# A change to a kernel

A Trainium2 kernel in Tile. Each change is traced through the code before it is run; then its result is given, and at the end why.

## The reference

~~~python
import math
import jax, jax.numpy as jnp
from jax import lax
import numpy as np
D_MODEL = 1024
BATCH = 1
SEQ = 1024
DEPTH = 1
CHUNK = 64
Q_BLOCK = 128
SB_HEADS = 8
SB_HEAD_DIM = 64
SB_WIDTH = SB_HEADS * SB_HEAD_DIM
DA_HEADS = 4
DA_HEAD_DIM = 64
DA_V_DIM = 2 * DA_HEAD_DIM
DA_QK_WIDTH = DA_HEADS * 2 * DA_HEAD_DIM
DA_V_WIDTH = DA_HEADS * DA_V_DIM
D_FF = 2816
N_SUB = 3
EPS = 1e-6
NEG = -1e30
IN_SIZES = (SB_WIDTH, SB_WIDTH, SB_WIDTH, DA_QK_WIDTH, DA_QK_WIDTH, DA_V_WIDTH, D_MODEL, D_MODEL)
IN_WIDTH = sum(IN_SIZES)
IN_SPLITS = tuple(int(v) for v in np.cumsum(IN_SIZES)[:-1])
kernel_name = "hybrid_stickbreak_diffattn_macaron_block"
def rms_norm(x, g):
    x32 = x.astype(jnp.float32)
    y = x32 * lax.rsqrt(jnp.mean(x32 * x32, axis=-1, keepdims=True) + EPS)
    return (y * g.astype(jnp.float32)).astype(x.dtype)
def swiglu(u, w_gate, w_up, w_down):
    return (jax.nn.silu(u @ w_gate) * (u @ w_up)) @ w_down
def to_blocks(t):
    b, h, s, d = t.shape
    return t.reshape(b, h, s // Q_BLOCK, Q_BLOCK, d).transpose(2, 0, 1, 3, 4)
def from_blocks(t):
    nb, b, h, qb, d = t.shape
    return t.transpose(1, 2, 0, 3, 4).reshape(b, h, nb * qb, d)
def stick_breaking_attention(q, k, v):
    s_len = q.shape[2]
    scale = 1.0 / math.sqrt(q.shape[-1])
    spos = jnp.arange(s_len)
    tpos = spos.reshape(s_len // Q_BLOCK, Q_BLOCK)
    def block(args):
        qi, ti = args
        z = jnp.einsum('bhqd,bhkd->bhqk', qi, k).astype(jnp.float32) * scale
        before = spos[None, :] < ti[:, None]
        log_fail = jnp.where(before, jax.nn.log_sigmoid(-z), 0.0)
        later = lax.cumsum(log_fail, axis=3, reverse=True) - log_fail
        w = jnp.where(before, jnp.exp(jax.nn.log_sigmoid(z) + later), 0.0)
        return jnp.einsum('bhqk,bhkd->bhqd', w.astype(v.dtype), v)
    return from_blocks(lax.map(block, (to_blocks(q), tpos)))
def differential_attention(q1, q2, k1, k2, v, lam):
    s_len = q1.shape[2]
    n_heads = q1.shape[1]
    scale = 1.0 / math.sqrt(q1.shape[-1])
    slopes = jnp.asarray(2.0 ** (-8.0 * (np.arange(n_heads) + 1) / n_heads), dtype=jnp.float32)
    spos = jnp.arange(s_len)
    tpos = spos.reshape(s_len // Q_BLOCK, Q_BLOCK)
    def block(args):
        qi1, qi2, ti = args
        allowed = (spos[None, :] // CHUNK) <= (ti[:, None] // CHUNK)
        dist = jnp.abs(ti[:, None] - spos[None, :]).astype(jnp.float32)
        bias = -slopes[:, None, None] * dist
        s1 = jnp.einsum('bhqd,bhkd->bhqk', qi1, k1).astype(jnp.float32) * scale + bias
        s2 = jnp.einsum('bhqd,bhkd->bhqk', qi2, k2).astype(jnp.float32) * scale + bias
        p = (jax.nn.softmax(jnp.where(allowed, s1, NEG), axis=-1)
             - lam * jax.nn.softmax(jnp.where(allowed, s2, NEG), axis=-1))
        return jnp.einsum('bhqk,bhkd->bhqd', p.astype(v.dtype), v)
    return from_blocks(lax.map(block, (to_blocks(q1), to_blocks(q2), tpos)))
def token_mixer(u, w_in, lq1, lk1, lq2, lk2, subln, w_branch_sb, w_branch_da, w_out, lambda_init):
    b, s, _ = u.shape
    proj = u @ w_in
    qa, ka, va, qd, kd, vd, ga, gd = jnp.split(proj, IN_SPLITS, axis=-1)
    def heads(t, h):
        return t.reshape(b, s, h, -1).transpose(0, 2, 1, 3)
    ya = stick_breaking_attention(heads(qa, SB_HEADS), heads(ka, SB_HEADS), heads(va, SB_HEADS))
    ya = ya.transpose(0, 2, 1, 3).reshape(b, s, SB_WIDTH)
    qd = qd.reshape(b, s, DA_HEADS, 2, DA_HEAD_DIM).transpose(0, 2, 3, 1, 4)
    kd = kd.reshape(b, s, DA_HEADS, 2, DA_HEAD_DIM).transpose(0, 2, 3, 1, 4)
    f32 = jnp.float32
    lam = (jnp.exp(jnp.sum(lq1.astype(f32) * lk1.astype(f32)))
           - jnp.exp(jnp.sum(lq2.astype(f32) * lk2.astype(f32))) + lambda_init)
    yd = differential_attention(qd[:, :, 0], qd[:, :, 1], kd[:, :, 0], kd[:, :, 1],
                                heads(vd, DA_HEADS), lam)
    yd = rms_norm(yd, subln) * (1.0 - lambda_init)
    yd = yd.transpose(0, 2, 1, 3).reshape(b, s, DA_V_WIDTH)
    merged = jax.nn.sigmoid(ga) * (ya @ w_branch_sb) + jax.nn.sigmoid(gd) * (yd @ w_branch_da)
    return merged @ w_out
def setup_inputs(seed: int = 0) -> dict:
    key = jax.random.key(seed)
    ks = jax.random.split(key, 24)
    f32 = jnp.float32
    def dense(k, shape, fan_in):
        return jax.random.normal(k, shape, f32) * fan_in ** -0.5
    L, D, F = DEPTH, D_MODEL, D_FF
    return {
        "x": jax.random.normal(ks[0], (BATCH, SEQ, D), f32),
        "c": jax.random.normal(ks[1], (BATCH, D), f32),
        "w_ada": dense(ks[2], (L, D, N_SUB * 3 * D), D),
        "b_ada": 0.01 * jax.random.normal(ks[3], (L, N_SUB * 3 * D), f32),
        "norm_pre": 1.0 + 0.05 * jax.random.normal(ks[4], (L, N_SUB, D), f32),
        "norm_post": 1.0 + 0.05 * jax.random.normal(ks[5], (L, N_SUB, D), f32),
        "ffn1_w_gate": dense(ks[6], (L, D, F), D),
        "ffn1_w_up": dense(ks[7], (L, D, F), D),
        "ffn1_w_down": dense(ks[8], (L, F, D), F),
        "w_in": dense(ks[9], (L, D, IN_WIDTH), D),
        "da_lambda_q1": 0.1 * jax.random.normal(ks[10], (L, DA_HEAD_DIM), f32),
        "da_lambda_k1": 0.1 * jax.random.normal(ks[11], (L, DA_HEAD_DIM), f32),
        "da_lambda_q2": 0.1 * jax.random.normal(ks[12], (L, DA_HEAD_DIM), f32),
        "da_lambda_k2": 0.1 * jax.random.normal(ks[13], (L, DA_HEAD_DIM), f32),
        "da_subln": 1.0 + 0.05 * jax.random.normal(ks[14], (L, DA_V_DIM), f32),
        "w_branch_sb": dense(ks[15], (L, SB_WIDTH, D), SB_WIDTH),
        "w_branch_da": dense(ks[16], (L, DA_V_WIDTH, D), DA_V_WIDTH),
        "w_out": dense(ks[17], (L, D, D), D),
        "ffn2_w_gate": dense(ks[18], (L, D, F), D),
        "ffn2_w_up": dense(ks[19], (L, D, F), D),
        "ffn2_w_down": dense(ks[20], (L, F, D), F),
    }
def reference(x, c, w_ada, b_ada, norm_pre, norm_post, ffn1_w_gate, ffn1_w_up, ffn1_w_down,
              w_in, da_lambda_q1, da_lambda_k1, da_lambda_q2, da_lambda_k2, da_subln,
              w_branch_sb, w_branch_da, w_out, ffn2_w_gate, ffn2_w_up, ffn2_w_down):
    b = x.shape[0]
    h = x
    for l in range(DEPTH):
        lambda_init = 0.8 - 0.6 * math.exp(-0.3 * l)
        mod = (jax.nn.silu(c) @ w_ada[l] + b_ada[l]).reshape(b, N_SUB, 3, D_MODEL)
        def sublayer(h, i, fn, resid_w):
            shift = mod[:, i, 0, None, :]
            scale = mod[:, i, 1, None, :]
            gate = mod[:, i, 2, None, :]
            u = rms_norm(h, norm_pre[l, i]) * (1.0 + scale) + shift
            return h + resid_w * gate * rms_norm(fn(u), norm_post[l, i])
        h = sublayer(h, 0, lambda u: swiglu(u, ffn1_w_gate[l], ffn1_w_up[l], ffn1_w_down[l]), 0.5)
        h = sublayer(h, 1, lambda u: token_mixer(u, w_in[l], da_lambda_q1[l], da_lambda_k1[l],
                                                 da_lambda_q2[l], da_lambda_k2[l], da_subln[l],
                                                 w_branch_sb[l], w_branch_da[l], w_out[l],
                                                 lambda_init), 1.0)
        h = sublayer(h, 2, lambda u: swiglu(u, ffn2_w_gate[l], ffn2_w_up[l], ffn2_w_down[l]), 0.5)
    return h
_drawn_inputs = setup_inputs
def setup_inputs(seed=0):
    import zlib
    import numpy as np
    out = dict(_drawn_inputs(seed))
    spreads = {}
    factors = {'b_ada': 3.752,
     'da_lambda_q1': 198.08,
     'da_subln': 3.326,
     'da_lambda_q2': 40.2,
     'da_lambda_k2': 8.0}
    for name, (base, spread) in spreads.items():
        noise = np.random.default_rng([zlib.crc32(name.encode()), seed]).standard_normal(out[name].shape)
        drawn = base * np.exp(spread * noise) if base else spread * noise
        out[name] = __import__('jax').numpy.asarray(drawn.astype(out[name].dtype))
    for name, factor in factors.items():
        out[name] = (out[name] * factor).astype(out[name].dtype)
    return out
~~~

## The kernel

This version passes the check below. Parts that the changes do not touch are left out, as marked.

~~~python
import math
from contextlib import ExitStack
import numpy as np
import concourse.bacc as bacc
import concourse.bass as bass
import concourse.tile as tile
from concourse import mybir
from concourse.bass_utils import run_bass_kernel_spmd
from concourse.masks import make_identity
F32 = mybir.dt.float32
F32R = mybir.dt.float32r
BF16 = mybir.dt.bfloat16
AF = mybir.ActivationFunctionType
ALU = mybir.AluOpType
PSUM = bass.MemoryType.PSUM
DRAM = bass.MemoryType.DRAM
P = 128
D = 1024
S = 1024
NK = D // P
NT = S // P
HALF = 512
DFF = 2816
NFF = DFF // P
EPS = 1e-6
NEG = -1e30
DA_HEADS = 4
HD = 64
LAMBDA_INIT = 0.8 - 0.6 * math.exp(-0.3 * 0)
NPAIR = NFF // 2
ROWS = 4
QT = 13
NFIRST = 3
STEPS = ((6, 8, 10), (0, 3, 6, 9), (1, 3, 5, 7), (2, 6, 9), (2, 5, 8), (4, 6, 8))
STG = 6
SB = 6
EXP_LN_TABLE = 6
SCALE = 1.0 / math.sqrt(HD)
def build(ctx, tc, A, out):
    nc = tc.nc
    V, ACT, PE, POOL, SP = nc.vector, nc.scalar, nc.tensor, nc.gpsimd, nc.sync
    const = ctx.enter_context(tc.tile_pool(name="const", bufs=1))
    dram = ctx.enter_context(tc.tile_pool(name="dram", bufs=1, space=DRAM))
    upool = ctx.enter_context(tc.tile_pool(name="upool", bufs=1))
    wpool = ctx.enter_context(tc.tile_pool(name="wpool", bufs=1))
    extra = {}
# ... lines 47 to 54 stand in the diff
    eps, lnb, warm = (few[:, n:n + 1] for n in range(3))
    V.memset(eps, EPS)
    V.memset(lnb, -32.0 * math.log(2.0))
    h_dram = [dram.tile([NT, P, D], F32, name=f"h_dram{i}") for i in range(2)]
    def bank_bufs(tag):
        return {"bufs": 6} if tag == "pa" else {}
    c_dram = dram.tile([1, D], F32, name="c_dram")
    def mod_sum(w, c, col, add, scale=1.0):
        return V.tensor_tensor_reduce(out=w, in0=w, in1=c, scale=scale, scalar=add, op0=ALU.mult, op1=ALU.add, accum_out=col)
    def mod_col(mp, j, c, add, scale=None):
        t = const.tile([P, NK], F32, name=f"modcol{j}")
        for k in range(NK):
            w = mp.tile([P, D], F32, name="wada", tag="row", bufs=ROWS - 1)
            SP.dma_start(w, A["wada"][j * NK + k])
            mod_sum(w, c, t[:, k:k + 1], add[:, k:k + 1], 1.0 if scale is None else scale[:, k:k + 1])
            yield
        return t
    def pre_cols(i):
        return badaT[:, (3 * i + 1) * NK:(3 * i + 2) * NK], npreT[:, i * NK:(i + 1) * NK]
    def post_cols(i):
        return badaT[:, (3 * i + 2) * NK:(3 * i + 3) * NK], npostT[:, i * NK:(i + 1) * NK]
    def prepare_pre(i):
        add, scale = pre_cols(i)
        return V.scalar_tensor_tensor(add, add, 1.0, scale, ALU.add, ALU.mult)
    def prepare_cols():
        for i in range(3):
            if i > 0:
                prepare_pre(i)
            add, scale = post_cols(i)
            V.tensor_scalar_mul(scale, scale, 1.0 if i == 1 else 0.5)
            V.tensor_mul(add, add, scale)
    def silu_c(mp):
        c = mp.tile([P, D], F32, name="csil", tag="csil")
        SP.dma_start(c, c_dram.broadcast_to([P, D]))
        return c
    def mods(mp, i, c):
        b = yield from mod_col(mp, 3 * i, c, badaT[:, 3 * i * NK:(3 * i + 1) * NK])
        a = yield from mod_col(mp, 3 * i + 1, c, *pre_cols(i))
        ab[i] = a, b
    def mod_gate(mp, i, c):
        g = yield from mod_col(mp, 3 * i + 2, c, *post_cols(i))
        row = dram.tile([1, D], F32, name=f"g_dram{i}")
        SP.dma_start(row.rearrange("o (k p) -> p (o k)", p=P), g)
        gates[i] = row.broadcast_to([P, D])
    ab, gates = {}, {}
    after = []
    started = []
    made = []
    def split(src, pool=None, tag="ws", bufs=4, eng=V):
        raw = wpool.tile([P, D], F32, name="raw", tag="raw", bufs=2)
        SP.dma_start(raw, src)
        h = (pool or wpool).tile([P, D], F32R, name="wsH", tag=tag + "H", bufs=bufs)
        l = (pool or wpool).tile([P, D], F32R, name="wsL", tag=tag + "L", bufs=bufs)
        made[:] = ACT.copy(h, raw).ins, eng.tensor_sub(l, raw, h.bitcast(F32)).ins
        return h, l
    def rstd_of(src, parts=1):
        junk = mpool.tile([P, D + 64], BF16, name="junk", tag="junk", bufs=1)
        ss = mpool.tile([P, 2], F32, name="ss", tag="ss", bufs=4)
        w = D // parts
        for n in range(parts):
            ACT.activation(junk[:, n * w:(n + 1) * w], src[:, n * w:(n + 1) * w], AF.Square, scale=1.0 / 32.0, accum_out=ss[:, n:n + 1])
        if parts == 2:
            V.tensor_add(ss[:, 0:1], ss[:, 0:1], ss[:, 1:2])
        sq = mpool.tile([P, 1], F32, name="sq", tag="sq", bufs=4)
        ACT.activation(sq, ss[:, 0:1], AF.Sqrt, bias=eps)
        r = mpool.tile([P, 1], F32, name="rs", tag="rs", bufs=4)
        V.reciprocal(r, sq)
# ... lines 122 to 132 left out
    def modulate(mp, ps, k, half, ab, mtag="u32", bufs=3, eng=V):
        a, b = ab
        u32 = mp.tile([P, HALF], F32, name="u32", tag=mtag, bufs=bufs)
        ACT.activation(u32, ps, AF.Identity, bias=b[:, k:k + 1], scale=a[:, k:k + 1])
# ... lines 137 to 140 left out
    def transposed(psum, hn, k, half, tag):
        ps = psum.tile([P, HALF], F32, name="tps", tag=tag, **bank_bufs(tag))
        for q in range(4):
            PE.transpose(ps[:, q * P:(q + 1) * P], hn[4 * half + q][:, k * P:(k + 1) * P], ident)
        return ps
    def transpose_half(mp, psum, hn, half, ab, ks=range(NK), tag="gu", **kw):
# ... lines 147 to 149 left out
    def mm3(ps, pairs):
        n = len(pairs)
        for i, ((aH, aL), (bH, bL)) in enumerate(pairs):
            PE.matmul(ps, aH, bH, start=i == 0, stop=False)
            PE.matmul(ps, aH, bL, start=False, stop=False)
            PE.matmul(ps, aL, bH, start=False, stop=i == n - 1)
# ... lines 156 to 158 left out
    def rstds(pool, srcs):
        n = len(srcs)
        ss = pool.tile([P, 4], F32, name="ss4", tag="ss4", bufs=2)
        for j, src in enumerate(srcs):
            junk = mpool.tile([P, D + 64], BF16, name="junk", tag="junk", bufs=1)
            ACT.activation(junk[:, :D], src, AF.Square, scale=1.0 / 32.0, accum_out=ss[:, j:j + 1])
            yield
        sq = pool.tile([P, 4], F32, name="sq4", tag="sq4", bufs=2)
        ACT.activation(sq[:, :n], ss[:, :n], AF.Sqrt, bias=eps)
        r = pool.tile([P, 4], F32, name="rs4", tag="rs4", bufs=2)
        V.reciprocal(r[:, :n], sq[:, :n])
        return r
    def post_norm_tile(y, g, res, dst, parts=1, tail=False):
        r = rstd_of(y, parts)
        cuts = [slice(0, HALF), slice(HALF, D)] if tail else [slice(0, D)]
        for c in cuts:
            V.scalar_tensor_tensor(y[:, c], y[:, c], r, g[:, c], ALU.mult, ALU.mult)
        for c in cuts:
            V.tensor_add(y[:, c], y[:, c], res[:, c])
            SP.dma_start(dst[:, c], y[:, c])
    def halves(pool, src, tag, bufs, w=HALF, eng=V):
# ... lines 180 to 183 left out
        ACT.copy(h, src)
# ... lines 185 to 188 left out
    def half1_blocks(pools, fp, psum, hn, abi, tag, taken=None):
# ... lines 190 to 197 left out
        def tile(n):
            return fp.tile([P, HALF], F32, name=n, tag="q", bufs=QT)
        def put(n, j, t):
            h, l = TB[n]
            h, l = h[j], l[j]
            ACT.copy(h, t)
            V.tensor_sub(l, t, h.bitcast(F32))
        def block(n, k, half, scale, bias, tag):
            t = tile(n)
            ACT.activation(t, transposed(psum, hn, k, half, tag), AF.Identity, bias=bias, scale=scale)
            return t
        b22, t2, early = [], [], set()
        for j in range(4):
            t1 = block("t1", j, 0, a[:, j:j + 1], 0.0, "pa")
            b22.append(block("b22", j + 4, 1, a[:, j + 4:j + 5], b[:, j + 4:j + 5], tag))
            t2.append(tile("t2"))
# ... lines 214 to 216 left out
            if j in kept:
                V.tensor_sub(t2[j], kept.pop(j), t2[j])
                early.add(j)
# ... lines 220 to 239 left out
    def product(ps, w, bs, first, blocks=range(4)):
        H, L = w
        for k in blocks:
            ks = slice(k * P, (k + 1) * P)
            bH, bL = bs(k)
            PE.matmul(ps, H[:, ks], bH, start=first and k == 0, stop=False, skip_group_check=not first)
            PE.matmul(ps, H[:, ks], bL, start=False, stop=False, skip_group_check=not first)
            PE.matmul(ps, L[:, ks], bH, start=False, stop=k == 3, skip_group_check=not first)
    class Matrix:
# ... lines 249 to 254 left out
        def raw_halves(self, src, raw, **kw):
            if raw is None:
                raw = wpool.tile([P, 2, HALF], F32, name="raw", tag="raw", bufs=2)
                SP.dma_start(raw, src)
            self.r1 = raw
            return halves(wpool, raw.rearrange("p a b -> p (a b)"), "ws", 4, D, **kw)
        def sums(self, late, again, tag="s"):
            r1 = self.r1
            if again:
                pool, t = (wpool, "raw") if tag == "s" else (late, "r0")
                r1 = pool.tile([P, 2, HALF], F32, name="raw", tag=t, bufs=2)
                SP.dma_start(r1, self.src[:, 0:2])
            r2 = self.r2 = self.fp.tile([P, 2, HALF], F32, name="raw2", tag="raw2", bufs=2)
            SP.dma_start(r2, self.src[:, 2:4])
# ... lines 269 to 274 left out
            for j, n in ((1, "S1"), (0, "S2")):
                h, l = H[:, j * HALF:(j + 1) * HALF], L[:, j * HALF:(j + 1) * HALF]
                ACT.copy(h, s21[:, j])
# ... lines 278 to 315 left out
        def copy11(self):
            self.c11 = self.q()
            return ACT.copy(self.c11, self.bank)
# ... lines 319 to 328 left out
        def p6(self):
            product(self.bank, self.w["S2"], block_of("T2"), False)
            self.c12 = self.q()
            ACT.copy(self.c12, self.bank)
        def p5(self):
# ... lines 334 to 336 left out
            self.copied = ACT.copy(self.c22, self.b)
# ... lines 338 to 362 left out
    def rest_first(late, ms, done):
        for i, m in enumerate(ms[:2]):
# ... lines 365 to 367 left out
            if i:
                ms[2].sums(late, True)
            m.p3()
            m.p7()
        for m in ms[:2]:
            m.p4()
        ms[2].sums34()
        ms[2].last()
        for i in range(2, len(ms)):
            m, nxt = ms[i], ms[i + 1] if i + 1 < len(ms) else None
# ... lines 378 to 390 left out
        done(len(ms) - 1)
# ... lines 392 to 404 left out
    def store_queue(c):
        return POOL if c == NPAIR - 1 else SP
# ... lines 407 to 410 left out
    def down_sums(fp, late, src, c, hd):
        r1 = wpool.tile([P, 2, HALF], F32, name="raw", tag="raw", bufs=2)
        SP.dma_start(r1, src[:, 0:2])
        r2 = fp.tile([P, 2, HALF], F32, name="raw2", tag="raw2", bufs=2)
        SP.dma_start(r2, src[:, 2:4])
# ... lines 416 to 423 left out
    def ffn(wg, wu, wd, start, pending, steps_fn, per_pair, steps2_fn, i, res_src, dst):
        hd = {}
        with tc.tile_pool(name="ffa", bufs=1, side="left", reuse_waits="tile") as fp, \
                tc.tile_pool(name="ffa_ps", bufs=1, space=PSUM, reuse_waits="tile") as psum:
# ... lines 428 to 434 left out
            with tc.tile_pool(name="fft", bufs=1, side="left", reuse_waits="tile") as tp, ExitStack() as more:
# ... lines 436 to 441 left out
                with tc.tile_pool(name="ffs", bufs=1, side="left", reuse_waits="tile") as sp:
# ... lines 443 to 446 left out
                pools.append(more.enter_context(tc.tile_pool(name="fft2", bufs=1, side="left", reuse_waits="tile")))
# ... lines 448 to 454 left out
                with tc.tile_pool(name="late", bufs=1, side="right", reuse_waits="tile") as late:
# ... lines 456 to 482 left out
        with tc.tile_pool(name="ffb0", bufs=1, side="left", reuse_waits="tile") as np_, \
                tc.tile_pool(name="ffb", bufs=1, side="left", reuse_waits="tile") as fp, \
                tc.tile_pool(name="nrm", bufs=1, side="left", reuse_waits="tile") as nrm, \
                tc.tile_pool(name="ffb_ps", bufs=4, space=PSUM, reuse_waits="tile") as psum:
# ... lines 487 to 495 left out
            def raw(n, c, cols=slice(0, HALF)):
                t = fp.tile([P, HALF], F32, name="stg", tag="stg", bufs=STG)[:, cols]
                loads.append(SP.dma_start(t, (A[wd][c][:, B[n]] if n in B else hd[n, c])[:, cols]))
                return t
            def mm(ps, s, t, ts, first, last, check, part=(0, 1, 2)):
                (sH, sL), (tH, tL) = s, t
                for n, (a, b) in enumerate(((sH, tH), (sH, tL), (sL, tH))):
                    if n in part:
                        PE.matmul(ps, a[:, ts], b, start=first and n == 0, stop=last and n == 2, skip_group_check=not check)
            copies = []
            y = [y_tile(t) for t in range(NT)]
            d0, d1 = slice(0, HALF), slice(HALF, D)
            banks = {}
            def finish(t):
                res = np_.tile([P, D], F32, name="res", tag="res", bufs=res_bufs)
                SP.dma_start(res, res_src(t))
# ... lines 512 to 515 left out
            def finish_all(ts):
                res, late = {}, []
                def load_res(t):
                    res[t] = np_.tile([P, D], F32, name="res", tag="res", bufs=res_bufs)
                    SP.dma_start(res[t], res_src(t))
                def moved():
                    with tc.issue_after(loads[-1].ins):
                        while late:
                            late.pop(0)()
# ... lines 525 to 528 left out
                for j, t in enumerate(ts):
                    V.scalar_tensor_tensor(y[t], y[t], r[:, j:j + 1], grow, ALU.mult, ALU.mult)
                    V.tensor_add(y[t], y[t], res[t])
                    moved()
                    late.append(lambda t=t: SP.dma_start(dst(t), y[t]))
                    if j + 2 < len(ts):
                        late.append(lambda t=ts[j + 2]: load_res(t))
# ... lines 536 to 546 left out
            for p, (sn, tn, bk) in enumerate((("A11", "B11", "A"), ("A12", "B21", "B"), ("S2", "T2", "A"), ("S1", "T1", "B"),
# ... lines 548 to 550 left out
                if p == 2:
                    SP.dma_start(grow, gates[i])
# ... lines 553 to 555 left out
                if p < 6:
                    for c in range(NPAIR):
# ... lines 558 to 567 left out
                        def block(c, s, t, ms=range(4), **kw):
                            for m in ms:
                                mm(bank[m], s, t, slice(m * P, (m + 1) * P), fresh and c == 0, c == NPAIR - 1, fresh, **kw)
                        if p == 0 and c < STG // 2:
                            block(c, s, t, part=(0,))
                            held.append((c, s, t))
# ... lines 574 to 576 left out
                        elif p == 5 and c >= NPAIR - 3:
                            block(c, s, t, (0, 1))
                            held.append((c, s, t))
# ... lines 580 to 584 left out
                else:
# ... lines 586 to 589 left out
                    for h in range(2):
                        for c in range(NPAIR):
# ... lines 592 to 597 left out
                            with ExitStack() as ahead:
# ... lines 599 to 601 left out
                                r = raw(sn, c, slice(h * 256, (h + 1) * 256))
                                s = halves(fp, r, "sb", SB, 256)
                                if h == 0:
                                    ts.append(halves(fp, raw(tn, c), "tb", NPAIR))
                            for m in range(2):
                                mm(bank[2 * h + m], s, ts[c], slice(m * P, (m + 1) * P), False, c == NPAIR - 1, False)
                            if h == 1:
                                next(turned, None)
                        for m in (2 * h, 2 * h + 1):
                            ACT.copy(y[4 + m][:, d0], bank[m])
# ... lines 612 to 621 left out
                for m in range(4):
                    if p == 0:
                        ACT.copy(y[m][:, d0], bank[m])
                    elif p == 1:
                        V.tensor_add(y[m][:, d0], bank[m], y[m][:, d0])
                    elif p == 2:
                        ACT.copy(y[m][:, d1], bank[m])
                    elif p == 3:
                        copies.append((V.tensor_copy if m % 2 else ACT.copy)(y[4 + m][:, d1], bank[m]).ins)
# ... lines 631 to 634 left out
                    elif p == 5:
                        copies.append(V.tensor_add(y[4 + m][:, d1], bank[m], y[4 + m][:, d1]).ins)
# ... lines 637 to 650 left out
    def load_x(t):
        xt.append(y_tile(t))
        SP.dma_start(xt[t], A["x"][t * P:(t + 1) * P, :])
    def start0(fp, psum, mats):
        with tc.tile_pool(name="ff0", bufs=1, side="left", reuse_waits="tile") as sp:
            start0_(sp, fp, psum, mats)
    def start0_(sp, fp, psum, mats):
        ccol = sp.tile([P, NK], F32, name="ccol", tag="ccol")
        SP.dma_start(ccol, A["ccol"])
# ... lines 660 to 662 left out
        SP.dma_start(colsT, A["colsT"])
# ... lines 664 to 677 left out
        for h in range(2):
            ps = psum.tile([P, HALF], F32, name="cps", tag="pa", bufs=6)
            for k in range(4):
                PE.matmul(ps[:, k * P:(k + 1) * P], ccol[:, 4 * h + k:4 * h + k + 1].broadcast_to([P, P]), ident, start=True, stop=True)
            spread.append((c[:, h * HALF:(h + 1) * HALF], ps))
        acol = const.tile([P, NK], F32, name="acol0")
        bcol = const.tile([P, NK], F32, name="bcol0")
        ab[0] = acol, bcol
        rows, raws = {}, {}
        def load_row(j):
            rows[j] = sp.tile([P, D], F32, name="w0", tag="row", bufs=10)
            SP.dma_start(rows[j], A["wada"][j])
        def load_raw(i):
            raws[i] = sp.tile([P, 2, HALF], F32, name="raw0", tag="raw0", bufs=4)
            SP.dma_start(raws[i], mats[i].src[:, 0:2])
# ... lines 693 to 701 left out
        def scale(k):
            add, mul = pre_cols(0)
            return on_v(mod_sum, rows[NK + k], c, acol[:, k:k + 1], add[:, k:k + 1], mul[:, k:k + 1])
        ss = sp.tile([P, NT], F32, name="ss8", tag="ss8")
        sq = sp.tile([P, NT], F32, name="sq8", tag="sq8")
        rs = sp.tile([P, NT], F32, name="rs8", tag="rs8")
        def square(t):
            junk = mpool.tile([P, D + 64], BF16, name="junk", tag="junk", bufs=1)
            on_a(ACT.activation, junk[:, :D], xt[t], AF.Square, scale=1.0 / 32.0, accum_out=ss[:, t:t + 1])
        def root(t0, t1):
            on_a(ACT.activation, sq[:, t0:t1], ss[:, t0:t1], AF.Sqrt, bias=eps)
        def inverse(t0, t1):
            on_v(V.reciprocal, rs[:, t0:t1], sq[:, t0:t1])
# ... lines 715 to 719 left out
        def weights(m, raw):
# ... lines 721 to 724 left out
            on_a(ACT.copy, H, flat)
# ... lines 726 to 744 left out
        scale(0)
        ps = transposed(psum, xt, 0, 0, "y")
        for k in range(NK):
            pool, tag, bufs = (sp, "u32", 3) if k < 4 else (fp, "q", QT)
            u32 = pool.tile([P, HALF], F32, name="u32", tag=tag, bufs=bufs)
            on_a(ACT.activation, u32, ps, AF.Identity, bias=bcol[:, k:k + 1], scale=acol[:, k:k + 1])
# ... lines 751 to 753 left out
            on_a(ACT.copy, H, u32)
# ... lines 755 to 767 left out
            if k + 1 < NK:
# ... lines 769 to 772 left out
                scale(k + 1)
# ... lines 774 to 801 left out
        started.append(queued["V"])
        SP.dma_start(c_dram, c[0:1, :])
# ... lines 804 to 825 left out
def mixer(e):
# ... lines 827 to 831 left out
    V, ACT, PE, POOL, SP = nc.vector, nc.scalar, nc.tensor, nc.gpsimd, nc.sync
# ... lines 833 to 837 left out
    with tc.tile_pool(name="mixa", bufs=1, side="left", reuse_waits="tile") as pa, \
            tc.tile_pool(name="mix_ps", bufs=2, space=PSUM, reuse_waits="tile") as psum, stack:
        lo, hi = slice(0, HD), slice(HD, P)
        class Job:
# ... lines 842 to 854 left out
            def product(self, ps, pairs):
                n = len(pairs)
                for i, ((aH, aL), (bH, bL)) in enumerate(pairs):
                    PE.matmul(ps, aH, bH, start=i == 0, stop=False)
                    yield
                    PE.matmul(ps, aH, bL, start=False, stop=False)
                    yield
                    PE.matmul(ps, aL, bH, start=False, stop=i == n - 1)
# ... lines 863 to 873 left out
        class QJob(Job):
            def __init__(self, block, scale):
                super().__init__([A["win"][block]])
                self.scale = scale
            def half(self, half):
# ... lines 879 to 881 left out
                sl = slice(half * HALF, (half + 1) * HALF)
                ps = yield from self.columns(half)
                for i, (rh, rl) in enumerate(((lo, hi), (hi, lo))):
                    ACT.mul(q[rh, i, sl], ps[rh], self.scale)
                    V.scalar_tensor_tensor(q[rl, i, sl], ps[rh], self.scale, q[rh, i, sl].bitcast(F32), ALU.mult, ALU.subtract)
        class KJob(Job):
            def __init__(self, block):
                super().__init__([A["win"][block]])
            def half(self, half):
# ... lines 891 to 894 left out
                sl = slice(half * HALF, (half + 1) * HALF)
                ps = yield from self.columns(half)
                for i, (rh, rl) in enumerate(((lo, hi), (hi, lo))):
                    ACT.copy(kd[rh, i, sl], ps[rh])
# ... lines 899 to 901 left out
        class GateJob(Job):
# ... lines 903 to 905 left out
            def half(self, half):
                ps = yield from self.columns(half)
                gt = pa.tile([P, HALF], F32, name="gt", tag="gt", bufs=2)
                ACT.copy(gt, ps)
                SP.dma_start(self.dst[:, half * HALF:(half + 1) * HALF], gt)
        class VJob(Job):
# ... lines 912 to 914 left out
            def half(self, half):
                if half == 0:
                    self.out = pa.tile([P, NT, 4, 2, HD] if self.sb else [P, NT, 2, 256], F32R, name="v", tag="v")
                v = self.out
                for t in range(4 * half, 4 * half + 4):
                    ts = slice((t % 4) * P, (t % 4 + 1) * P)
                    ps = psum.tile([P, HALF], F32, name="vps", tag="z", bufs=3)[:, :256]
                    pairs = []
                    for k in range(NK):
                        uH, uL = U[k, half]
                        cs = slice((k % 4) * 256, (k % 4 + 1) * 256)
                        wH, wL = self.w[k // 4]
                        pairs.append(((uH[:, ts], uL[:, ts]), (wH[:, cs], wL[:, cs])))
                    yield from self.product(ps, pairs)
                    src = ps.rearrange("p (h d) -> p h d", d=HD) if self.sb else ps
                    H, L = (v[:, t, :, 0], v[:, t, :, 1]) if self.sb else (v[:, t, 0], v[:, t, 1])
                    ACT.copy(H, src)
# ... lines 932 to 945 left out
        def advance_(n):
            for _ in range(n):
                while jobs:
# ... lines 949 to 953 left out
                    jobs.pop(0)
        def qk(q, k, i, qb, c0, c1):
            z = psum.tile([P, HALF], F32, name="z", tag="z", bufs=3)[:, :c1 - c0]
            qs = slice(qb * P, (qb + 1) * P)
            kd, kl = k
            PE.matmul(z, q[:, i, qs], kd[:, i, c0:c1], start=True, stop=False)
            last_pe[0] = PE.matmul(z, q[:, i, qs], kl[:, i, c0:c1], start=False, stop=True)
            return z
        def pieces(qb):
            L = (qb + 1) * P
            return L, [(c0, min(c0 + HALF, L)) for c0 in range(0, L, HALF)]
        hook = [None]
        def av(w0, w1, j, fill):
            def transpose(g):
                ps = psum.tile([P, 2, 256], F32, name="trp", tag="tr", bufs=2)
                for i in range(2):
                    kb = 2 * g + i
                    ks = slice(kb * P, (kb + 1) * P)
                    if kb <= 2 * j:
                        PE.transpose(ps[:, i, :P], w0[:, ks], ident)
                    last_pe[0] = PE.transpose(ps[:, i, P:] if kb <= 2 * j else ps[:, i, :P], w1[:, ks], ident)
# ... lines 975 to 977 left out
                ACT.copy(h, ps)
                V.tensor_sub(l, ps, h.bitcast(F32))
                return tH, tL
            def group(low, g, t):
                for i in range(2):
                    kb = 2 * g + i
                    last = kb == 2 * j + 1
                    qs = slice(P, 256) if last else slice(0, 256)
                    mms(low, kb, t[:, i, :P] if last else t[:, i], qs, kb == 0 and not low, last and low == 1)
            def hooked():
                if hook[0] is not None:
                    hook[0]()
                    hook[0] = None
            nxt = transpose(0)
            mms = yield
            if j == 0:
                hooked()
            for g in range(j + 1):
                tH, tL = nxt
                if g < j:
                    nxt = transpose(g + 1)
                    if g == j - 1:
                        hooked()
                fill(2)
                group(0, g, tH)
                if g:
                    group(1, g - 1, low)
                low = tL
            group(1, j, low)
        def run_av(it, mms):
            try:
                it.send(mms)
            except StopIteration:
                pass
        def y_dst(branch, k, rows, j):
            return y_d[branch, j // 2, k // 2, rows, k % 2, (j % 2) * 256:(j % 2 + 1) * 256]
        def sb_weights(hp, par, j, q, k, fill):
            ws = []
            for qb in (2 * j, 2 * j + 1):
                L, cuts = pieces(qb)
                be = mp.tile([P, S], F32, name="be", tag="wa", bufs=4)
                f = mp.tile([P, S], F32, name="f", tag="wb", bufs=2)
                for c0, c1 in cuts:
                    z = qk(q, k, par, qb, c0, c1)
                    if c1 == L:
                        PE.matmul(z[:, c1 - P - c0:], identb, mask_sb, start=False, stop=True, skip_group_check=True)
                    ACT.activation(be[:, c0:c1], z, AF.Sigmoid)
                    last_act[0] = ACT.activation(f[:, c0:c1], z, AF.Sigmoid, scale=-1.0)
                    fill(1)
                yield
                fr = f[:, :L][:, ::-1]
                V.tensor_tensor_scan(fr, fr, fr, 1.0, ALU.mult, ALU.bypass)
                V.tensor_mul(be[:, :L - 1], be[:, :L - 1], f[:, 1:L])
                ws.append(be)
            yield ws
        def sb_out(hp, par, j, it, vt, fill):
            h = 2 * hp + par
            pav = psum.tile([P, HALF], F32, name="pav", tag="av", bufs=1)
            def mms(low, kb, w, qs, first, last):
                PE.matmul(pav[:, qs], vt[:, kb, h % 4].rearrange("p a d -> p (a d)"), w, start=first, stop=last)
            run_av(it, mms)
            y = mp.tile([P, 256], F32, name="ysb", tag="y32", bufs=2)
            ACT.copy(y[:HD], pav[hi, :256])
            V.tensor_add(y[:HD], pav[lo, :256], y[:HD])
            SP.dma_start(y_dst(0, hp, (lo, hi)[par], j), y[:HD])
        def da_weights(h, j, q, k, fill):
# ... lines 1044 to 1049 stand in the diff
                    ex = mp.tile([P, S], F32, name="ex", tag="wa" if m == 0 else "wb", bufs=4 if m == 0 else 2)
                    mx = mp.tile([P, 2], F32, name="mx", tag="mx", bufs=4)
                    for i, (c0, c1) in enumerate(cuts):
                        z = qk(q, k, m, qb, c0, c1)
                        V.tensor_tensor_reduce(out=ex[:, c0:c1], in0=z, in1=dist[:, S - L + c0:S - L + c1], op0=ALU.subtract,
                                               op1=ALU.max, scale=1.0, scalar=NEG, accum_out=mx[:, i:i + 1])
                        fill(1)
                    nm = mp.tile([P, 1], F32, name="nm", tag="nm", bufs=4)
                    if len(cuts) == 2:
                        V.tensor_max(mx[:, 0:1], mx[:, 0:1], mx[:, 1:2])
                    V.tensor_scalar_mul(nm, mx[:, 0:1], -slope)
                    sm = mp.tile([P, 1], F32, name="sm", tag="sm", bufs=4)
                    ACT.activation(ex[:, :L], ex[:, :L], AF.Exp, bias=nm, scale=slope, accum_out=sm)
                    r = mp.tile([P, 1], F32, name="r", tag="r", bufs=4)
                    V.reciprocal(r, sm)
                    es.append(ex)
                    rs.append(r)
                r2 = mp.tile([P, 1], F32, name="r2", tag="r2", bufs=4)
                V.tensor_mul(r2, rs[1], lam)
                V.tensor_scalar_mul(es[1][:, :L], es[1][:, :L], r2)
                V.scalar_tensor_tensor(es[0][:, :L], es[0][:, :L], rs[0], es[1][:, :L], ALU.mult, ALU.subtract)
                ws.append(es[0])
            return ws
        def da_out(h, j, it, vt, fill):
            pav = psum.tile([P, HALF], F32, name="pav", tag="av", bufs=1)
            o = pav[:, :256]
            def mms(low, kb, w, qs, first, last):
                cs = slice((h % 2) * P, (h % 2 + 1) * P)
                last_pe[0] = PE.matmul(o[:, qs], vt[:, kb, 0, cs], w, start=first, stop=last)
# ... lines 1079 to 1101 stand in the diff
            h = u - 4
            slope = 2.0 ** (-8.0 * (h + 1) / DA_HEADS)
            return QJob(12 + h, SCALE / slope), KJob(16 + h)
        cur = qk_jobs(0)
        vjob = VJob(0, 0)
        first = [cur[0], cur[1], vjob]
        with tc.issue_after(n.after[0][10 * NPAIR].ins):
            for job in first:
                job.load()
        half1 = n.pending(pa, psum, tag="tr", mtag="gt", bufs=2)
        for half in range(2):
            for job in first:
                for i, _ in enumerate(job.half(half)):
                    if half == 0 and job is vjob and i >= 32 and i % 8 == 0:
                        next(half1, None)
            if half == 0:
                list(half1)
        n.yp.close()
        mp = stack.enter_context(tc.tile_pool(name="mixb", bufs=1, side="right", reuse_waits="tile"))
        identb = mp.tile([P, P], BF16, name="identb")
        V.tensor_copy(identb, ident)
        mask_sb = mp.tile([P, P], BF16, name="mask_sb")
        SP.dma_start(mask_sb, A["mask_sb"])
        dist = mp.tile([P, S], F32, name="dist")
        SP.dma_start(dist, A["dist"])
        subT = mp.tile([P, 16], F32, name="subT")[:, :1]
        SP.dma_start(subT, A["subT"])
        subs = mp.tile([P, 1], F32, name="subs")
# ... lines 1130 to 1139 stand in the diff
            V.reduce_sum(d, lq, axis=mybir.AxisListType.X)
            ex = mp.tile([P, 1], F32, name=f"le{i}")
            ACT.activation(ex, d, AF.Exp)
            e2.append(ex)
        V.tensor_sub(lam, e2[0], e2[1])
        V.tensor_scalar_add(lam, lam, LAMBDA_INIT)
        gates = [GateJob(g // 8, g % 8) for g in range(16)]
        for job in gates[-4:]:
            job.order = (1, 0)
        n_gates = [1, 1, 2, 2, 2, 2, 2, 4]
        carry = None
        order = ExitStack()
        for u in range(8):
            sb = u < 4
            if u == 4:
                with tc.issue_after(last_act[0].ins):
                    load = ACT.add_instruction(mybir.InstLoadActFuncSet(
                        name=nc.get_next_instruction_name(), engine=ACT.engine, act_func_set_id=EXP_LN_TABLE))
                order.enter_context(tc.issue_after(load.ins if hasattr(load, "ins") else load))
            unit_jobs = []
            nxt = None
            if u < 7:
                nxt = qk_jobs(u + 1)
                unit_jobs += nxt
            for _ in range(n_gates[u]):
                unit_jobs.append(gates.pop(0))
            jobs.extend(unit_jobs)
            total = 48 * len(jobs) - (24 if u == 7 else 0)
            steps = [(par, j) for par in range(2) for j in range(NT // 2)] if sb else [(0, j) for j in range(NT // 2)]
            wt = [.5, .5, .5, 1, 3] if u == 7 else [1] * (len(steps) + 1)
            points = sum(wt[si + 1] * (2 * (j + 1) + (not sb)) + wt[si] * sum(len(pieces(qb)[1]) for qb in (2 * j, 2 * j + 1)) * (1 if sb else 2)
                         for si, (_, j) in enumerate(steps))
            done[0] = 0
            seen = [0]
            def fill(n):
                seen[0] += n * wt[si]
                advance(max(0, min(total, int(total * seen[0] / points)) - done[0]))
            q, k = cur[0].out, cur[1].out
            if u == 7:
                y0 = [pa.tile([P, 2, 2, HALF], F32, name="y0", tag=t, bufs=2) for t in ("q", "kd")]
                for kp in range(2):
                    SP.dma_start(y0[0][:, kp], y_d[0, 0, kp])
            keep[0] = u == 7
            for si, (par, j) in enumerate(steps):
                if sb:
                    blocks = sb_weights(u, par, j, q, k, fill)
                    next(blocks)
                if carry is not None:
                    next(carry[0])
                if sb:
                    next(blocks)
                    done_ws = []
                    hook[0] = lambda: done_ws.append(next(blocks))
                else:
                    ws = da_weights(u - 4, j, q, k, fill)
                if carry is not None:
                    carry[1]()
                if sb:
                    if hook[0] is not None:
                        hook[0]()
                        hook[0] = None
                    ws = done_ws[0]
                if si == 0 and u % 2 == 0 and u > 0:
                    vjob = VJob(u // 4, u % 4 // 2)
                    while vjob.step():
                        pass
                it = av(ws[0], ws[1], j, fill)
                if sb:
                    carry = it, lambda par=par, j=j, it=it, u=u, vt=vjob.out, fill=fill: sb_out(u, par, j, it, vt, fill)
                else:
                    carry = it, lambda j=j, it=it, u=u, vt=vjob.out, fill=fill: da_out(u - 4, j, it, vt, fill)
            if u == 7:
# ... lines 1212 to 1217 stand in the diff
            cur = nxt
        for kp in range(2):
            SP.dma_start(y0[1][:, kp], y_d[1, 0, kp])
        while jobs:
            advance(1)
        order.close()
        def y_halves(src, br, kp):
            row = []
            for i in range(2):
                H, L = n.u_tile("H", br * 4 + kp * 2 + i, 1), n.u_tile("L", br * 4 + kp * 2 + i, 1)
                ACT.copy(H, src[:, i])
                V.tensor_sub(L, src[:, i], H.bitcast(F32))
                row.append((H, L))
            return row
        ys0 = [[x for kp in range(2) for x in y_halves(y0[br][:, kp], br, kp)] for br in range(2)]
    n.open_y()
    with stack0, tc.tile_pool(name="mrg", bufs=1, side="left", reuse_waits="tile") as mp, \
            tc.tile_pool(name="mrg_ps", bufs=4, space=PSUM, reuse_waits="tile") as psum:
        hn = []
        grow = mp.tile([P, D], F32, name="grow1", tag="grow")
        SP.dma_start(grow, n.gates[1])
        for half in range(2):
            sl = slice(half * HALF, (half + 1) * HALF)
            ys = [] if half else ys0
            behind = ExitStack()
            if half:
                for ins in turn:
                    behind.enter_context(tc.issue_after(ins))
            with behind:
                for br in range(2 * half):
                    row = []
                    for kp in range(2):
                        raw = mp.tile([P, 2, HALF], F32, name="yraw", tag="yraw", bufs=2)
                        SP.dma_start(raw, y_d[br, half, kp])
                        row += y_halves(raw, br, kp)
                    ys.append(row)
            mT = []
            for c2 in range(NK // 2):
                wb = [split(A[w][c2]) for w in ("wbs", "wbd")]
                for ci in range(2):
                    c = 2 * c2 + ci
                    parts = []
                    for br in range(2):
                        wH, wL = wb[br]
                        gt = mp.tile([P, HALF], F32, name="gt2", tag="gt2", bufs=4)
                        SP.dma_start(gt, g_d[br, c, :, sl])
                        with tc.issue_after(turn[0]) if half and c2 == 0 else ExitStack():
                            ACT.activation(gt, gt, AF.Sigmoid)
                        ps = psum.tile([P, HALF], F32, name="bps", tag="gu")
                        mm3(ps, [((wH[:, k * 256 + ci * P:k * 256 + (ci + 1) * P], wL[:, k * 256 + ci * P:k * 256 + (ci + 1) * P]),
                                  ys[br][k]) for k in range(4)])
                        V.tensor_mul(gt, ps, gt)
                        parts.append(gt)
                    V.tensor_add(parts[0], parts[0], parts[1])
                    mH = mp.tile([P, HALF], F32R, name="mH", tag=f"mH{c}")
                    mL = mp.tile([P, HALF], F32R, name="mL", tag=f"mL{c}")
                    ACT.copy(mH, parts[0])
                    V.tensor_sub(mL, parts[0], mH.bitcast(F32))
                    mT.append((mH, mL))
            y = [n.y_tile(4 * half + t) for t in range(4)]
            for q in range(2):
                ns = slice(q * HALF, (q + 1) * HALF)
                wo = [split(A["wo"][q, kp], *((mp, "wx", 2) if q == 1 and kp < 2 else ())) for kp in range(4)]
# ... lines 1281 to 1284 left out
                for t in range(4):
                    ts = slice(t * P, (t + 1) * P)
# ... lines 1287 to 1290 left out
                    ACT.copy(y[t][:, ns], ps)
                    if q == 1:
                        tt = 4 * half + t
                        res = mp.tile([P, D], F32, name="res2", tag="res2", bufs=2)
                        SP.dma_start(res, n.h_dram[0][tt])
# ... lines 1296 to 1348 left out
~~~

## The check

Each version is built for the chip and then run in the instruction-level simulator with its race detector on. The run must end, and the outputs must be finite and agree with the reference within bounds. A version can fail by a data race, a semaphore race, a deadlock, NaN or inf, wrong values, a read of memory that it has not written, or a refusal by the build. The simulator fills memory that was never written with NaN and refuses most reads of bytes that still belong to an earlier tile. Tile gives a tile its slot at its first write; tiles of one tag take their slots in the order in which the code first writes them, while other ready work may be reordered; a deadlock over slots is found when the kernel is built. The race detector takes semaphore waits and drains, with what follows from them, as order. Queue order serves between TensorE's matmuls and transposes, except in the row-tile case below; on another engine it does not order a compute instruction's write after an earlier compute instruction's read, whatever the distance. It also counts as data races, when nothing orders them, two engines on one PSUM bank and 32-partition quadrant, reads included; two matmuls from different row tiles of one tiling mode into one bank and quadrant; and two Pool instructions in which different Q7 cores both read or both write the same 16 partitions, the cores being counted from each operand's start partition. A wait on an engine's compute instruction covers its earlier compute instructions. Most reads of SBUF or PSUM bytes last written under another tensor's name are refused, padding included.

## Change 1, to the kernel above

~~~diff
--- before.py
+++ after.py
@@ -47,8 +47,8 @@
     mpool = ctx.enter_context(tc.tile_pool(name="mpool", bufs=1))
     ident = const.tile([P, P], F32, name="ident")
     make_identity(nc, ident)
-    ones = const.tile([P, P], F32, name="ones")
-    V.memset(ones, 1.0)
+    ones = const.tile([P, P], F32R, name="ones")
+    V.memset(ones.bitcast(F32), 1.0)
     colsT = const.tile([P, 128], F32, name="colsT")
     badaT, npreT, npostT = colsT[:, :72], colsT[:, 72:96], colsT[:, 96:120]
     few = const.tile([P, 24], F32, name="few")
@@ -1044,6 +1044,8 @@
             slope = 2.0 ** (-8.0 * (h + 1) / DA_HEADS)
             ws = []
             for qb in (2 * j, 2 * j + 1):
+                if qb % 2:
+                    next_norm()
                 L, cuts = pieces(qb)
                 es, rs = [], []
                 for m in range(2):
@@ -1079,23 +1081,35 @@
                 if not low:
                     PE.matmul(o[:, qs], vt[:, kb, 1, cs], w, start=False, stop=False)
             run_av(it, mms)
-            ms = mp.tile([P, 280], F32, name="ms", tag="ms", bufs=1)[:, :256]
             y = mp.tile([P, 256], F32, name="yda", tag="y32", bufs=2)
-            ACT.activation(ms, o, AF.Square)
+            sq = mp.tile([P, 256], F32, name="sq", tag="ln", bufs=1)
+            msH = mp.tile([P, 256], F32R, name="msH", tag="msH", bufs=1)
+            msL = mp.tile([P, 280], F32R, name="msL", tag="ms", bufs=1)[:, :256]
+            ACT.activation(sq, o, AF.Square)
+            ACT.copy(msH, sq)
             ACT.copy(y, o)
+            V.tensor_sub(msL, sq, msH.bitcast(F32))
             fill(1)
-            pn = psum.tile([P, HALF], F32, name="pn", tag="z", bufs=3)[:, :256]
-            PE.matmul(pn, n.ones, ms, start=True, stop=True)
-            V.tensor_scalar(ms, pn, 1.0 / P, EPS, ALU.mult, ALU.add)
-            ln = mp.tile([P, 256], F32, name="ln", tag="ln", bufs=1)
-            ACT.activation(ln, ms, AF.Ln, scale=2.0 ** -64)
-            ACT.activation(ln, ln, AF.Exp, scale=-0.5, bias=n.lnb)
-            V.tensor_mul(ms, ms, ln)
-            V.tensor_mul(ms, ms, ln)
-            V.tensor_scalar(ms, ms, -0.5, 1.5, ALU.mult, ALU.add)
-            V.scalar_tensor_tensor(ln, ln, subs, ms, ALU.mult, ALU.mult)
-            V.tensor_mul(y, y, ln)
-            SP.dma_start(y_dst(1, h, slice(0, P), j), y)
+            def norm():
+                pn = psum.tile([P, HALF], F32, name="pn", tag="z", bufs=3)[:, :256]
+                PE.matmul(pn, n.ones, msH, start=True, stop=False)
+                PE.matmul(pn, n.ones, msL, start=False, stop=True)
+                ms = mp.tile([P, 280], F32, name="ms", tag="ms", bufs=1)[:, :256]
+                V.tensor_scalar(ms, pn, 1.0 / P, EPS, ALU.mult, ALU.add)
+                ln = mp.tile([P, 256], F32, name="ln", tag="ln", bufs=1)
+                ACT.activation(ln, ms, AF.Ln, scale=2.0 ** -64)
+                ACT.activation(ln, ln, AF.Exp, scale=-0.5, bias=n.lnb)
+                V.tensor_mul(ms, ms, ln)
+                V.tensor_mul(ms, ms, ln)
+                V.tensor_scalar(ms, ms, -0.5, 1.5, ALU.mult, ALU.add)
+                V.scalar_tensor_tensor(ln, ln, subs, ms, ALU.mult, ALU.mult)
+                V.tensor_mul(y, y, ln)
+                SP.dma_start(y_dst(1, h, slice(0, P), j), y)
+            norms.append(norm)
+        norms = []
+        def next_norm():
+            if norms:
+                norms.pop(0)()
         def qk_jobs(u):
             if u < 4:
                 return QJob(u, SCALE), KJob(4 + u)
@@ -1130,10 +1144,10 @@
         V.tensor_scalar_mul(subs, subT, 1.0 - LAMBDA_INIT)
         lam = mp.tile([P, 1], F32, name="lam")
         e2 = []
+        lqk = mp.tile([P, 4 * HD], F32, name="lqk", tag="ln", bufs=1)
         for i in range(2):
-            lq = mp.tile([P, HD], F32, name=f"lq{i}", tag="lq", bufs=2)
+            lq, lk = lqk[:, 2 * i * HD:(2 * i + 1) * HD], lqk[:, (2 * i + 1) * HD:(2 * i + 2) * HD]
             SP.dma_start(lq, A[f"lq{i + 1}"].broadcast_to([P, HD]))
-            lk = mp.tile([P, HD], F32, name=f"lk{i}", tag="lk", bufs=2)
             SP.dma_start(lk, A[f"lk{i + 1}"].broadcast_to([P, HD]))
             V.tensor_mul(lq, lq, lk)
             d = mp.tile([P, 1], F32, name=f"ld{i}")
@@ -1212,6 +1226,7 @@
                 si = len(steps)
                 next(carry[0])
                 carry[1]()
+                next_norm()
             if nxt is not None:
                 while any(x in jobs for x in nxt):
                     advance(1)
~~~

### Trace

1. The diff, in order.
- Hunk 1: `ones` [128,128] becomes F32R, filled by `V.memset(ones.bitcast(F32), 1.0)`.
- Hunk 2: `da_weights` calls `next_norm()` once per call, at the odd `qb`.
- Hunk 3: `da_out` now writes `sq` (tag "ln"), `msH` (new tag, 1 KiB, one slot), `msL` (tag "ms") and `y` (tag "y32", two slots). The rest moves into a closure `norm()` appended to `norms`. The closure uses PSUM tag "z" for `pn`, then `ms` (tag "ms") and `ln` (tag "ln").
- Hunk 4: `lq` and `lk` become column ranges of one `lqk` [128,256] in tag "ln".
- Hunk 5: one `next_norm()` follows the `carry[1]()` of unit 7's tail.

2. Hunk 1, operands. `n.ones` and `msH`/`msL` are now all F32R, so both operands of each new matmul share a dtype. 1.0 is exact under any rounding. Could the builder refuse an F32R operand written through an F32 view? The Trainium skill does not say. This stays a small open risk. Other readers of `ones` may sit in lines left out; the printed ones are only the two in `norm`.

3. Hunk 4, `lqk`. The halves written by the DMAs are 0:64 and 64:128 for i=0, then 128:192 and 192:256 for i=1. `V.tensor_mul(lq, lq, lk)` and `V.reduce_sum(d, lq...)` read only these. Each range is loaded before it is read, and both operands start at partition 0. The next tile of tag "ln" is the first `sq`, after `reduce_sum`; its write must wait for that release.

4. Split arithmetic. `msH` is the rounded square and `msL = sq - msH`, so `pn = ones·msH + ones·msL` sums the squares across partitions, as before. `start=True` on the first and `stop=True` on the second form one group over one bank's 256 columns. `ACT.activation(sq, o, Square)` and `ACT.copy(y, o)` read `pav` on one engine, and the sub reads only SBUF. No second engine is added on the `pav` bank.

5. Closure capture: does a deferred `norm` see the right `h`, `j`, `y`? They are locals of that `da_out` call, one frame per call, so later calls do not rebind them. `subs` is set before the loop.

6. Count of appends and pops. Each step runs `da_weights` (one pop attempt) and then `carry[1]()`.
- u=4, si=0: pop finds nothing; the carry is unit 3's last `sb_out`. Nothing is appended.
- u=4, si=1: pop finds nothing; `da_out(h=0,j=0)` appends one.
- u=4, si=2: pop runs norm(0,0); `da_out(0,1)` appends.
- Middle trip u=5, si=0: pop runs norm(0,2); `da_out(0,3)` appends. One is pending after each step.
- u=7, si=2: `da_out(3,1)` appends.
- u=7, si=3: pop runs norm(3,1); `da_out(3,2)` appends. One is pending.
- Tail: `next(carry[0])`, `carry[1]()` runs `da_out(3,3)`, which appends. Two are pending: (3,2) and (3,3). The added `next_norm()` does `norms.pop(0)()` and runs (3,2) only.

7. Check of that total. There are 16 `da_out` calls, hence 16 appends. There are 16 `da_weights` calls, of which the first two pop nothing, leaving 14 runs; the tail makes 15. The diff adds every mention of `next_norm`, so no unprinted line calls it. norm(3,3) is never traced on any path.

8. What does norm(3,3) own? `SP.dma_start(y_dst(1, h, slice(0, P), j), y)`, with h=3, j=3: `y_d[1, 3//2, 3//2, 0:128, 3%2, 256:512]` = `y_d[1, 1, 1, :, 1, 256:512]`. `sb_out` writes branch 0 only, and other (h,j) pairs address other blocks. That 128 x 256 block therefore has no printed writer.

9. Who reads it? In the merge, half 1, br=1, kp=1: `SP.dma_start(raw, y_d[br, half, kp])` takes all of `y_d[1,1,1]`, both middle indices and 512 columns, so it includes the block. `y_halves(raw, br, kp)` then feeds `ACT.copy(H, src[:, 1])` and the matmuls of `w_branch_da`. Never-written bytes are NaN in the simulator. The definition of `y_d` is in lines left out; an initial fill there would have served no purpose when all 32 blocks were stored.

10. Does the build stop earlier on slots? At the tail the code order is `msH3`, `msL3`, then norm(3,2) reading `msH2`, `msL2`, with one slot each. `msH3`'s first write waits for `msH2`'s release, which is the `pn` matmul traced later. Is there a cycle? That matmul needs only `msH2`, `msL2`, `ones` and a "z" bank, none dependent on `msH3`, and ready work may move ahead. After it, `msH3` is copied and `msL3` written. `msL3` has no reader, so it is released after the write and `ms` of norm(3,2) can take the slot. `sq3` ends at the same sub, so `ln` follows. `y32` holds y(3,2) and y(3,3) in its two slots. No circular chain results from the printed lines, though it leans on the scheduler moving that PE work forward.

11. Ordinary trips for slots. With one pending, the norm is traced before the next `da_out`: `msL`→`ms`→`msL` and `sq`→`ln`→`sq` alternate in code order and each release precedes the next first write. `ms` is first written from `pn`, after both matmuls read `msL`. `pn` takes its turn among three "z" banks between score tiles and is released by one V read.

12. Weighing. The missing final norm is certain on every schedule: the half-1 merge loads a DRAM block that nothing wrote. NaN in the output is the consequence, and the first event is the read itself. Less likely is a slot deadlock at build from the tail's reversed order, or a refusal of the bitcast memset. Forecast: failure by reading never-written memory, with NaN as the nearest alternative label.

Verdict before the run: it reads memory that it has not written, or goes out of bounds (chance of passing: 3 in 100).

### Result

The version produced NaN or inf.

~~~text
NonfiniteError: y_d_6029 has 32768 nan elements, 25%
~~~

## Trying a fix

Steps 6 to 9 found this fault. The 32768 NaN elements are the unstored 128 x 256 block of `norm` for h=3, j=3; 25% is its share of the 131072 elements that one `y_d[1, 1, 1]` load reads. The tail needs a second pop.

~~~diff
--- before.py
+++ after.py
@@ -1226,4 +1226,5 @@
                 si = len(steps)
                 next(carry[0])
+                next_norm()
                 carry[1]()
                 next_norm()
~~~

The tail now pops (3,2) before the last `da_out` and (3,3) after it, so 16 appends meet 16 runs and every block is stored before the half-1 merge. The one-slot tiles keep the order of the ordinary steps, and `y32` still holds two tiles. The added `pn` takes one more turn in tag "z" and adds no space. A small risk remains in accuracy or in a fault that the early NaN hid. Chance of passing: 92 in 100.

The patched version passed the check.

The pass confirms that the tail lacked a run of `norm`, and that the new order there builds and gives values within bounds; the patched version was not run on a chip. The patch cures the fault and keeps the deferral. It also moves norm(3,2), which is now traced before the last `da_out` and not after it. The hunks passed together, so none is proven alone.

## Why change 1 failed

The deciding rule, one run for each appended closure, comes from the code: a closure that is appended and not called traces no instruction, its store included. Before the change the store stood in the body of `da_out`, so each call issued it and no count could go wrong. A chip would be harmed: the merge would take whatever bytes that DRAM block held (not run).

The trace in hindsight. The cause was found, but the outcome named first was not the reported one: step 12's "failure by reading never-written memory, with NaN as the nearest alternative label" should have put NaN first, since the unwritten block was reported as NaN elements. Steps 6 to 9 decided it, and they hold.

Step 11 has one wrong detail, that "both matmuls read `msL`": the first reads `msH` and only the second reads `msL`, and its slot argument stands. The first result settles step 10's doubt, since the program was built with the reversed tail order, and step 2's, since the build accepted the F32R `ones` filled through an F32 view. Step 9 left open whether lines left out fill `y_d`; the NaN count shows that this block was not filled.

To carry over. When work is deferred into a list of closures, count appends against pops over the whole loop and its tail, including the pops that find the list empty, and check that the last closure's store is issued before its reader.
